# A change to a kernel

A Trainium2 kernel in raw Bass. Each change is traced through the code before it is run; then its result is given, and at the end why.

## The inputs

From the reference program:

~~~python
D_MODEL = 1024
BATCH = 1
SEQ = 512
DEPTH = 1
CHUNK = 64
EPS = 1e-6
A_HEADS = 8
A_HEAD_DIM = 64
A_WIDTH = A_HEADS * A_HEAD_DIM
A_LEFT_CHUNKS = 8
A_MAX_REL = 128
B_HEADS = 8
B_KEY_DIM = 64
B_VAL_DIM = 64
B_KWIDTH = B_HEADS * B_KEY_DIM
B_VWIDTH = B_HEADS * B_VAL_DIM
C_HEADS = 8
C_Q_RANK = 256
C_KV_RANK = 128
C_NOPE = 64
C_ROPE = 32
C_V = 64
C_WIDTH = C_HEADS * C_V
C_QBLOCK = 128
ROPE_BASE = 10000.0
N_BRANCH = 3
BRANCH_WIDTH = 512
D_FF = 4 * D_MODEL
IN_SPLIT_SIZES = (A_WIDTH, A_WIDTH, A_WIDTH,
                  B_KWIDTH, B_KWIDTH, B_VWIDTH, B_VWIDTH,
                  C_Q_RANK, C_KV_RANK, C_ROPE,
                  N_BRANCH * D_MODEL)
IN_COLS = sum(IN_SPLIT_SIZES)
DEPTH_2 = 2
HEAD_DIM = 64
N_FOX_HEADS = D_MODEL // (2 * HEAD_DIM)
N_RET_HEADS = D_MODEL // (2 * HEAD_DIM)
FOX_WIDTH = N_FOX_HEADS * HEAD_DIM
RET_WIDTH = N_RET_HEADS * HEAD_DIM
MIX_WIDTH = FOX_WIDTH + RET_WIDTH
D_FF_2 = -(-8 * D_MODEL // (3 * 128)) * 128
CONV_WIDTH = 3
def setup_inputs(seed=0):
    out = dict(first_inputs(seed))
    for name, value in second_inputs(seed + 1).items():
        if name != "x":
            out[name + "_2"] = value
    return out
def setup_inputs(seed=0):
    import zlib
    import numpy as np
    out = dict(_drawn_inputs(seed))
    spreads = {}
    factors = {'rel_bias': 8.766,
     'mla_q_norm_g': 7.885,
     'mla_kv_norm_g': 6.112,
     'forget_bias_2': 25.696,
     'conv_b_2': 8.0,
     'ple_norm_w_2': 5.489,
     'hgrn_norm_g': 6.527}
    for name, (base, spread) in spreads.items():
        noise = np.random.default_rng([zlib.crc32(name.encode()), seed]).standard_normal(out[name].shape)
        drawn = base * np.exp(spread * noise) if base else spread * noise
        out[name] = __import__('jax').numpy.asarray(drawn.astype(out[name].dtype))
    for name, factor in factors.items():
        out[name] = (out[name] * factor).astype(out[name].dtype)
    return out
~~~

## The kernel

This version passes the check below. Parts that the changes do not touch are left out, as marked.

~~~python
import numpy as np
import concourse.bass as bass
from concourse import mybir
F32 = mybir.dt.float32
F32R = mybir.dt.float32r
U32 = mybir.dt.uint32
I32 = mybir.dt.int32
ALU = mybir.AluOpType
ACT = mybir.ActivationFunctionType
AX = mybir.AxisListType
P = 128
T = 512
D = 1024
KD = D // P
# ... lines 15 to 21 left out
LAYERS = 2
# ... lines 23 to 39 left out
N_PANELS = N_BLOCK1 + LAYERS * PER_LAYER
# ... lines 41 to 45 left out
for _name, _n in [("one", 1), ("eps", 1), ("gn_eps", 1), ("inv_freq", 1), ("mix_g", KD), ("ffn_g", KD), ("q_g", 2), ("kv_g", 1),
                  ("hgrn_g", 1), ("lb", PAIRS), ("mid_g", KD), ("final_g", KD), ("mid_attn", KD), ("attn_w", LAYERS * KD), ("ffn_w", LAYERS * KD),
                  ("ple_w", LAYERS * KD), ("f_bias", LAYERS), ("conv_b", LAYERS * FT2), ("conv_w", LAYERS * FT2 * 3)]:
# ... lines 49 to 51 left out
def build(nc, dram, out):
# ... lines 53 to 72 left out
    probs = sb("probs", [P, 2, T])
# ... lines 74 to 138 left out
    def attn_tiles(l):
        return (y_hi, y_lo, 4) if l else (act_hi, act_lo, 0)
# ... lines 141 to 146 left out
    def S(name, start=0):
# ... lines 148 to 180 left out
    with block as blk:
        @blk.sync
        def _(sp):
# ... lines 184 to 223 left out
            for l in range(LAYERS):
# ... lines 225 to 234 left out
        def _(pe):
# ... lines 236 to 578 left out
            for l in range(LAYERS):
                layer = l * PER_LAYER
                attn_in, attn_base = attn_tiles(l)[0:2], attn_tiles(l)[2]
# ... lines 582 to 684 left out
        def _(act):
# ... lines 686 to 735 left out
            def norm_tile(r, k, odd, gains, i0=0, dst=(act_hi, act_lo, 0)):
                norm_high(r, k, gains, i0, dst)
                norm_square(r, k, odd)
# ... lines 739 to 951 left out
            split_ahead(0, 0, N_O, 8, lambda k, odd: norm_tile(1, k, odd, "ffn_g"))
            three_more(0, 0, N_FF)
            norm_factor(1)
            def hidden_chunk(i, last, skip=0):
# ... lines 956 to 964 left out
                split_ahead(i * 8, i * 16, N_FF + 8, 8, lambda k, odd: norm_tile(2, k, odd, "mid_attn") if last else None)
# ... lines 966 to 972 left out
            for l in range(LAYERS):
# ... lines 974 to 1000 left out
                                act.dma_start(swapped[l][j][to:to + HD // 2, :], wab[at:at + HD // 2, p + (r_query, r_key)[j], :]
                                              ).then_inc(S(f"r_swap{j}"), 16)
                    def weights(qt):
                        if qt < 4:
                            high(half + p * 2, full + p * 4, N_BLOCK1 + O_R + LOOK + qt)
                    softmax_pair(pair + 8, weights, gates_r, -1.0)
                for p in range(PAIRS):
                    pair_f(p)
                act.wait_ge(gemm_done, full + panel_done(N_BLOCK1 + O_O - 1))
                for p in range(1, PAIRS):
                    act.dma_start(decay_tile[p][:, :, :], dram["decay"][p]).then_inc(S(f"decay_loaded{p}"), 16)
                for j in range(2):
                    high(half, full, N_BLOCK1 + O_O + LOOK + j)
                for p in range(PAIRS):
                    in_place(ACT.Silu, "r_g", "r_gsilu", l * 4 + p, wb[:, p + 4, :])
                ln_exp_table()
                for p in range(PAIRS):
                    act.wait_ge(S("r_pv"), l * 4 + (p + 1))
                    nc.scalar.copy(wa[:, p, :], ret_out[p % 2][:, :])
                    nc.scalar.activation(square_r(p), ret_out[p % 2][:, :], ACT.Square).then_inc(S("r_sq"), 1)
                for p in range(PAIRS):
                    act.wait_ge(S("r_var"), l * 4 + (p + 1))
                    factor(square_r(p), ret_bank[p], 1.0, "gn_eps").then_inc(S("r_rstd"), 1)
                for j in range(KD):
                    if j < KD - 2:
                        high(half, full, N_BLOCK1 + O_O + LOOK + 2 + j)
                    norm_tile(l * 3 + 3, j, j % 2, "ffn_w", l * KD)
                three_more(half, full, N_BLOCK1 + O_FFN[0])
                norm_factor(l * 3 + 3)
                act.dma_start(wv[:, 0:2, :], dram["p"][l]).then_inc(S("e_loaded"), 16)
                done = 0
                for ch, count in enumerate(CHUNKS2):
                    first = N_BLOCK1 + O_FFN[ch]
                    def two_tiles(i, skip=0):
                        for j in range(4):
                            if j >= skip:
                                high(half + i * 2, full + i * 4, first + LOOK + j)
                            if j % 2:
                                act.wait_ge(S("h_conv"), l * FT2 + i * 2 + (done + j // 2 + 1))
                                nc.scalar.activation(probs_t[:, 1, :], probs_t[:, 0, :],
                                                     ACT.Gelu).then_inc(S("h_gelu"), 1)
                                high_of_tile("h", l * FT2 + i * 2 + (done + j // 2), y_hi[:, i * 2 + j // 2, :],
                                             probs[:, 0, :])
                    if ch == 0:
                        two_tiles(0, 3)
                    with act.Fori(1 if ch == 0 else 0, count // 2) as i:
                        two_tiles(i)
                    if ch == 2:
                        ln_exp_table()
                    split_ahead(half, full, first + 2 * count, 8, None if ch < 2 else
                                lambda k, odd: norm_tile(l * 3 + 4, k, odd, "ple_w", l * KD))
                    if ch == 0:
                        act.wait_ge(S("e_loaded"), l * 16 + 16)
                        for k in range(2):
                            nc.scalar.copy(y_hi[:, 8 + k, :], wv[:, k, :]).then_inc(S("e_hi"), 1)
                    done += count
                for m in range(KD):
                    if m % 3 == 0:
                        high(half, full, N_BLOCK1 + O_PLE + LOOK + m // 3)
                    if m in (2, 5, 7):
                        act.wait_ge(gemm_done, full + panel_done(N_BLOCK1 + O_PLE + m // 3))
                    else:
                        act.wait_ge(S("e_done"), l * 5 + (1, 2, 0, 3, 4, 0, 5)[m])
                    settle(act)
                    nc.scalar.copy(wa[:, m, :], acc[:, ple_bank[m], :]).then_inc(S("e_free"), 1)
                    if m == 6:
                        act.drain().then_inc(acc_free, 2)
                act.drain().then_inc(acc_free, 1)
                three_more(half, full, N_BLOCK1 + O_GATE)
                norm_factor(l * 3 + 4)
                def last_norm(j):
                    act.wait_ge(S("norm_x"), 8 * KD - KD + j + 1)
                    settle(act)
                    if j < 6:
                        nc.scalar.activation(wb[:, j, :], x[:, j, :], ACT.Copy, scale=par("final_g", j)
                                             ).then_inc(S("norm_hi"), 1)
                    if j < KD - 1:
                        act.wait_ge(S("norm_added", 2), 8 * KD + j + 1)
                    square = probs_t[:, j % 2, :] if j < 5 else last_squares[j - 5]
                    nc.scalar.activation(square, x[:, j, :], ACT.Square).then_inc(S("norm_sq"), 1)
# ... lines 1081 to 1086 stand in the diff
                    if j == KD - 2 and l + 1 < LAYERS:
# ... lines 1088 to 1094 stand in the diff
                        high(half, full, N_BLOCK1 + PER_LAYER + LOOK + j)
                    norm_factor(l * 3 + 5)
                else:
                    last_norm(KD - 1)
            act.wait_ge(S("norm_sum"), 9)
            nc.scalar.activation(rstd[:, :], sc[:, 0, :], ACT.Ln, bias=par("eps"), scale=1.0 / D)
            act.drain()
            nc.scalar.activation(last_rstd, rstd[:, :], ACT.Exp, scale=-0.5).then_inc(S("norm_rstd"), 1)
            nc.scalar.activation(rstd[:, :], rstd[:, :], ACT.Exp, scale=-0.5).then_inc(S("last_rstd"), 1)
            for ready, i, k in (("out_ready", 2, 3), ("out_ready", 4, 5), ("out_ready_too", 2, 1), ("out_ready", 6, 7)):
                act.wait_ge(S(ready), i)
                act.dma_start(out[k * P:(k + 1) * P, :], wb[:, k, :]).then_inc(S("out_stored"), 16)
            act.wait_ge(S("out_stored"), 16 * KD)
        @blk.vector
        def _(dve):
            v = nc.vector
            dve.wait_ge(started, 1)
            def each(layer, first, count, body):
                fours = count // 4 if count >= 8 else 0
                if fours:
                    with dve.Fori(0, fours) as i:
                        for j in range(4):
                            body(layer + i * 4 + (first + j), (first + j) % 4, i * 4 + j)
                for j in range(4 * fours, count):
                    body(layer + (first + j), (first + j) % 4, j)
            def evacuate(layer, first, count, dst_of, signal=None):
                def one(n, slot, i):
                    dve.wait_ge(gemm_done, panel_done(n))
                    v.tensor_tensor(dst_of(i), acc[:, slot, :], rstd[:, :], ALU.mult).then_inc(acc_free, 1)
                    if signal:
                        dve.drain().then_inc(S(signal), 1)
                each(layer, first, count, one)
            def add_to_x(layer, first, normed=None):
                def one(n, slot, i):
                    dve.wait_ge(gemm_done, panel_done(n))
                    v.tensor_tensor(x[:, i, :], x[:, i, :], acc[:, slot, :], ALU.add).then_inc(acc_free, 1)
                    if normed:
                        dve.drain().then_inc(S("norm_x"), 1)
                        norm_tile(normed[0], i, slot % 2 ^ first % 2, *normed[1:])
                if normed:
                    norm_start(normed[0] == 2)
                each(layer, first, 8, one)
                if normed:
                    norm_end()
            def low_of_tile(name, k, src, hi, lo):
                dve.wait_ge(S(name + "_hi"), k + 1)
                v.tensor_tensor(lo, src, hi, ALU.subtract).then_inc(S(name + "_split"), 1)
                dve.drain()
            def norm_start(both=False):
                v.memset(probs[:, 0:2 if both else 1, :], 0.0)
                dve.drain()
            def norm_low(r, k, gains, i0=0, dst=(act_hi, act_lo, 0)):
                dve.wait_ge(S("norm_hi"), r * 8 + k + 1)
                hi, lo = (half[:, dst[2] + k, :] for half in dst[0:2])
                v.scalar_tensor_tensor(lo, x[:, k, :], par(gains, i0 + k), hi,
                                       ALU.mult, ALU.subtract).then_inc(S("norm_split"), 1)
            def norm_add(r, k, odd):
                dve.wait_ge(S("norm_sq"), r * 8 + k + 1)
                last = v.tensor_tensor(probs[:, 0, :], probs[:, 0, :], probs_t[:, odd, :], ALU.add)
                if r == 2:
                    last = v.tensor_tensor(probs[:, 1, :], probs[:, 1, :], mid_squares[odd], ALU.add)
                last.then_inc(S("norm_added", 2), 1)
            def norm_tile(r, k, odd, gains, i0=0, dst=(act_hi, act_lo, 0)):
                if gains:
                    norm_low(r, k, gains, i0, dst)
                norm_add(r, k, odd)
            def norm_end():
                dve.drain().then_inc(S("norm_total"), 1)
            def split_here(src, tile, done):
                v.tensor_copy(y_hi[:, tile, :], src)
                dve.drain()
                v.tensor_tensor(y_lo[:, tile, :], src, y_hi[:, tile, :], ALU.subtract).then_inc(S(done), 1)
            def copy_values(name, pair, bank):
                dve.wait_ge(S(name + "_vt"), pair + 1)
                v.tensor_copy(vcur[:, :, :], bank.rearrange("p (t f) -> p t f", f=P)).then_inc(S(name + "_v"), 1)
            def guest(n, slot, dst, signal=None):
                dve.wait_ge(gemm_done, panel_done(n))
                v.tensor_tensor(dst, acc[:, slot, :], rstd[:, :], ALU.mult).then_inc(acc_free, 1)
                dve.drain()
                if signal:
# ... lines 1175 to 1232 left out
            for k in range(KD):
# ... lines 1234 to 1237 left out
                norm_low(0, k, "mix_g")
            for k in range(KD):
                norm_add(0, k, k % 2)
# ... lines 1241 to 1244 left out
            gains = [params[:, PARAMS[name][0]:PARAMS[name][0] + KD] for name in ("mid_attn", "mid_g", "attn_w")]
# ... lines 1246 to 1346 left out
            def pair_b(p, last):
# ... lines 1348 to 1353 left out
                def collect(n):
# ... lines 1355 to 1359 left out
                    elif h < P:
                        mask = masks[:, n - 3, :].bitcast(U32).rearrange("p (o b h) -> p o b h", o=1, h=h)
                    for hh in range(2):
# ... lines 1363 to 1365 left out
                        elif h == 256:
                            last = v.tensor_copy(s_256[:, hh, :, :], bank.rearrange("p (i q) -> p i q", i=2))
                        elif h == P:
# ... lines 1369 to 1529 left out
            for l in range(LAYERS):
# ... lines 1531 to 1613 left out
                for p in range(PAIRS):
                    pair_f(p)
                def decayed(p):
                    pair = l * 4 + p
                    dve.wait_ge(S("r_vt"), pair + 1)
                    heads = value_bank.rearrange("p (h f) -> p h f", f=HD)
                    v.tensor_reduce(head_sums[:, :, 0], heads, AX.X, ALU.add, negate=True)
                    dve.drain()
                    v.scalar_tensor_tensor(v_ret[p % 2].rearrange("p t (h f) -> p (t h) f", f=HD),
                                           head_sums[:, :, :].broadcast_to([P, 2 * TT, HD]), 1.0 / HD, heads,
                                           ALU.mult, ALU.add).then_inc(S("r_v"), 1)
                    dve.wait_ge(S(f"decay_loaded{p}"), l * 16 + 16)
                    for u in range(8):
                        jt, hh = divmod(u, 2)
                        w = T - jt * P
                        dve.wait_ge(S("r_s"), pair * 8 + (u + 1))
                        v.tensor_tensor(s_ret[p % 2][hh][:, s_off[jt]:s_off[jt] + w], lev_bank[u % 4][:, 0:w],
                                        decay_tile[p][:, hh, 0:w], ALU.mult).then_inc(S("r_sfree", 4), 1)
                    dve.drain().then_inc(S("r_st", 1), 1)
                for p in range(PAIRS):
                    decayed(p)
                dve.wait_ge(S("r_gsilu"), l * 4 + 4)
                for p in range(PAIRS):
                    dve.wait_ge(S("r_sq"), l * 4 + (p + 1))
                    v.tensor_tensor(wb[:, p + 4, :], wb[:, p + 4, :], wa[:, p, :], ALU.mult)
                dve.drain()
                for p in range(PAIRS):
                    o = wa[:, p, :]
                    dve.wait_ge(S("r_rstd"), l * 4 + (p + 1))
                    v.tensor_tensor(o, wb[:, p + 4, :], square_r(p), ALU.mult)
                    dve.drain()
                    split_here(o, p + 4, "r_y")
                    dve.drain()
                add_to_x(layer, N_BLOCK1 + O_O, (l * 3 + 3, "ffn_w", l * KD))
                dve.wait_ge(S("norm_rstd"), l * 3 + 4)
                settle(dve)
                v.memset(padded[:, 0:2], 0.0)
                done = 0
                for ch, tiles in enumerate(CHUNKS2):
                    first = N_BLOCK1 + O_FFN[ch]
                    with dve.Fori(0, tiles // 2) as i:
                        for j in range(2):
                            n = layer + i * 4 + (first + 2 * j)
                            slot = (first + 2 * j) % 4
                            tile = l * FT2 + i * 2 + (done + j)
                            y_tile = i * 2 + j
                            conv = probs_t[:, 0, :]
                            dve.wait_ge(gemm_done, panel_done(n))
                            v.tensor_tensor(padded[:, 2:T + 2], acc[:, slot, :], rstd[:, :], ALU.mult).then_inc(acc_free, 1)
                            dve.drain()
                            v.tensor_scalar(conv, padded[:, 0:T], par("conv_w", tile * 3), par("conv_b", tile),
                                            ALU.mult, ALU.add)
                            dve.drain()
                            v.scalar_tensor_tensor(conv, padded[:, 1:T + 1], par("conv_w", tile * 3 + 1), conv,
                                                   ALU.mult, ALU.add)
                            dve.drain()
                            v.scalar_tensor_tensor(conv, padded[:, 2:T + 2], par("conv_w", tile * 3 + 2), conv,
                                                   ALU.mult, ALU.add).then_inc(S("h_conv"), 1)
                            dve.wait_ge(S("h_gelu"), tile + 1)
                            v.tensor_tensor(probs_t[:, 1, :], probs_t[:, 1, :], rstd[:, :], ALU.mult)
                            dve.drain()
                            dve.wait_ge(gemm_done, panel_done(n + 1))
                            v.tensor_tensor(probs[:, 0, :], acc[:, (slot + 1) % 4, :], probs_t[:, 1, :],
                                            ALU.mult).then_inc(acc_free, 1)
                            dve.drain().then_inc(S("h_h"), 1)
                            low_of_tile("h", tile, probs[:, 0, :], y_hi[:, y_tile, :], y_lo[:, y_tile, :])
                    add_to_x(layer, first + 2 * tiles, (l * 3 + 4, "ple_w", l * KD) if ch == 2 else None)
                    if ch == 0:
                        for k in range(2):
                            dve.wait_ge(S("e_hi"), l * 2 + (k + 1))
                            v.tensor_tensor(y_lo[:, 8 + k, :], wv[:, k, :], y_hi[:, 8 + k, :],
                                            ALU.subtract).then_inc(S("e_split"), 1)
                    done += tiles
                dve.wait_ge(S("norm_rstd"), l * 3 + 5)
                settle(dve)
                dve.wait_ge(S("e_free"), l * 8 + 8)
                settle(dve)
                norm_start()
                def gate_panel(j):
                    guest(layer + (N_BLOCK1 + O_GATE + j), (O_GATE + j) % 4, wb[:, j, :], "e_g")
# ... lines 1694 to 1711 stand in the diff
                        norm_add(8, j - 1, (j - 1) % 2)
                if l + 1 < LAYERS:
                    norm_end()
            dve.wait_ge(S("norm_rstd"), 9)
            for k in range(2, KD):
                if k < 6:
                    last = v.tensor_tensor(wb[:, k, :], wb[:, k, :], last_rstd, ALU.mult)
                else:
                    last = v.scalar_tensor_tensor(wb[:, k, :], x[:, k, :], par("final_g", k), last_rstd,
                                                  ALU.mult, ALU.mult)
                last.then_inc(S("out_ready"), 1)
        @blk.gpsimd
        def _(pool):
            for name, start in starts.items():
                pool.sem_inc(sems[name], start)
            pool.sem_inc(started, 1)
            def low(n, slot, width=1024, start=0, stop=None):
                pool.wait_ge(hi_done, n + 1)
                stop = stop or width
                for at in range(start, stop, 256):
                    cut = slice(at, at + 256)
                    last = nc.gpsimd.tensor_tensor(w_lo[:, slot, cut], raw[:, slot % 2, cut], w_hi[:, slot, cut],
                                                   ALU.subtract)
                if stop == width:
                    last.then_inc(lo_done, 1)
                return last
            def lows(first, count, widths=(1024,) * 4):
                with pool.Fori(0, count // 4) as i:
                    for j in range(4):
                        low(i * 4 + (first + j), (first + j) % 4, widths[(first + j) % 4])
                for n in range(first + count // 4 * 4, first + count):
                    low(n, n % 4, widths[n % 4])
            def forget_low(n):
                slot = n % 4
                high = w_hi[:, slot, :].rearrange("p (k m) -> p k m", m=P)[:, :, FL_LOW:FL_LOW + HEADS]
                full = raw[:, slot % 2, :].rearrange("p (k m) -> p k m", m=P)[:, :, FL_LOW:FL_LOW + HEADS]
                pool.wait_ge(hi_done, n + 1)
                nc.gpsimd.tensor_tensor(high, full, high, ALU.subtract).then_inc(lo_done, 1)
            pool.wait_ge(S("first_lo"), 2)
            pool.nop().then_inc(lo_done, 1)
            low(1, 1, 1024, 0, 512).then_inc(S("second_lo"), 1)
            low(1, 1, 1024, 512)
            for n in range(2, 4):
                low(n, n % 4)
            lows(4, N_MA + LOOK - 4)
            LOW_PARTS = {3: (0, 512, 0, 256), 4: (0, 512, 256, 512), 5: (1, 512, 0, 256), 6: (1, 512, 256, 512),
                         7: (2, 1024, 0, 512), 8: (2, 1024, 512, 1024), 9: (3, 1024, 0, 512)}
            for p in range(PAIRS):
                pool.wait_ge(S("b_cum_wide"), p + 1)
                for n in range(1, n_levels):
                    if n == 3:
                        pool.wait_ge(S("b_cum"), p + 1)
                    h = LEVELS[n]
                    cum = cums[:, {256: 2, 128: 1}.get(h, 0), :]
                    cum_key = key_256[:, :] if h >= P else qcur[:, 0, :]
                    (e0, e1), (c0, c1), k0 = halves(exponent_tile(n), h), halves(cum, h), halves(cum_key, h)[0]
                    mid = c0[:, :, h - 1:h].broadcast_to([P, T // (2 * h), h])
                    pool.wait_ge(S("b_x", 1), p * 9 + (max(n - 2, 0) + 1))
                    settle(pool)
                    nc.gpsimd.tensor_tensor(e0, mid, k0, ALU.subtract)
                    if h < HD:
                        nc.gpsimd.tensor_tensor(e1, c1, mid, ALU.subtract)
                    pool.drain().then_inc(S("b_d"), 1)
                    for part in {4: (3, 4), 6: (5, 6), 9: (7, 8, 9)}.get(n, ()):
                        j, width, start, stop = LOW_PARTS[part]
                        m = p * 4 + N_MA + LOOK + j
                        low(m, m % 4, width, start, stop)
                    if n < 3 and p:
                        m = p * 4 + N_MA + LOOK - 1
                        low(m, m % 4, 1024, 256 + n * 256, 512 + n * 256)
            m = N_C + LOOK - 1
            low(m, m % 4, 1024, 512)
            for n in range(N_C + LOOK, N_MB):
                low(n, n % 4, 1024 if n <= N_UP else 512)
            lows(N_MB, N_O - N_MB, (1024, 1024, 512, 512))
            lows(N_O, N_BLOCK1 - N_O)
            for l in range(LAYERS):
                forget_low(N_BLOCK1 + l * PER_LAYER)
                lows(N_BLOCK1 + l * PER_LAYER + 1, PER_LAYER - 1)
            pool.wait_ge(S("last_rstd"), 1)
# ... lines 1792 to 1839 left out
def lay_out(a):
# ... lines 1841 to 1860 left out
    for l in range(LAYERS):
# ... lines 1862 to 1890 left out
    arrays["p"] = f(a["p_2"])[:, 0].transpose(0, 2, 1).reshape(LAYERS, 2, P, T).transpose(0, 2, 1, 3)
    arrays["positions"] = f(a["positions"])[0]
    one = np.ones((P, 1), np.float32)
    bias8 = np.zeros((P, LAYERS), np.float32)
    bias8[:HEADS] = f(a["forget_bias_2"]).T
    conv_w = f(a["conv_w_2"]).reshape(LAYERS, 3, FT2, P).transpose(3, 0, 2, 1).reshape(P, -1)
    parts = {"one": one, "eps": one * np.float32(EPS), "gn_eps": one * np.float32(GN_EPS), "inv_freq": inv_freq,
# ... lines 1898 to 1900 left out
             "mid_g": columns(f(a["final_norm_g"])), "final_g": columns(f(a["final_norm_w_2"])), "mid_attn": np.zeros((P, KD), np.float32), "attn_w": columns(f(a["attn_norm_w_2"])),
# ... lines 1902 to 1919 left out
~~~

## The check

Each version is built for the chip and then run in the instruction-level simulator with its race detector on. The run must end, and the outputs must be finite and agree with the reference within bounds. A version can fail by a data race, a semaphore race, a deadlock, NaN or inf, wrong values, a read of memory that it has not written, or a refusal by the build. The simulator fills memory that was never written with NaN and refuses most reads of bytes that still belong to an earlier tile.

## Change 1, to the kernel above

~~~diff
--- before.py
+++ after.py
@@ -1081,6 +1081,8 @@
                 for j in range(KD):
                     if 0 < j < KD - 2 and (l + 1 < LAYERS or LOOK + 2 + j < KD):
                         high(half, full, N_BLOCK1 + O_GATE + LOOK + 2 + j)
+                    if l + 1 == LAYERS and j == KD - 1:
+                        last_norm(j - 1)
                     in_place(ACT.Sigmoid, "e_g", "e_gate", l * 8 + j, wb[:, j, :])
                     if j == KD - 1:
                         ln_exp_table()
@@ -1088,7 +1090,7 @@
                         high(half, full, N_BLOCK1 + PER_LAYER + LOOK)
                     if l + 1 < LAYERS:
                         norm_tile(l * 3 + 5, j, j % 2, "attn_w", l * KD + KD, attn_tiles(l + 1))
-                    elif j:
+                    elif 0 < j < KD - 1:
                         last_norm(j - 1)
                 if l + 1 < LAYERS:
                     for j in range(1, 3):
@@ -1694,18 +1696,20 @@
                 gate_panel(0)
                 for j in range(KD):
                     gate = wb[:, j, :]
-                    if l + 1 == LAYERS and j == KD - 2:
-                        gate_panel(j + 1)
                     dve.wait_ge(S("e_gate"), l * 8 + (j + 1))
                     settle(dve)
                     v.tensor_tensor(gate, gate, wa[:, j, :], ALU.mult)
                     dve.drain()
                     v.tensor_tensor(x[:, j, :], x[:, j, :], gate, ALU.add)
                     dve.drain().then_inc(S("norm_x"), 1)
-                    if j < KD - 2:
+                    if j < KD - 2 or l + 1 == LAYERS and j == KD - 2:
                         gate_panel(j + 1)
                     if l + 1 < LAYERS:
-                        norm_tile(l * 3 + 5, j, j % 2, "attn_w", l * KD + KD, attn_tiles(l + 1))
+                        if j == KD - 1:
+                            norm_add(l * 3 + 5, j - 1, (j - 1) % 2)
+                        norm_low(l * 3 + 5, j, "attn_w", l * KD + KD, attn_tiles(l + 1))
+                        if j != KD - 2:
+                            norm_add(l * 3 + 5, j, j % 2)
                         if j == KD - 2:
                             gate_panel(j + 1)
                     elif 0 < j < 6:
~~~

### Trace

1. Hunks in order.
   - ACT, first hunk: in the last layer (l=1), at j=7, `last_norm(6)` is issued before the Sigmoid of `wb[:, 7, :]`.
   - ACT, second hunk: the branch after the Sigmoid narrows to `0 < j < KD - 1`, so `last_norm(6)` is not issued twice.
   - DVE, third hunk, last layer: `gate_panel(7)` moves from the head of trip j=6 to after that trip's `norm_x` increment.
   - DVE, third hunk, layer 0: `norm_tile` is split into `norm_low` and `norm_add`. The add of tile 6 moves from trip 6 to trip 7, after trip 7's x update and before `norm_low(7)`. Buffers are `probs[:, 0, :]`, `probs_t`, `x`, the hi and lo halves and the gain columns; semaphores are `norm_hi`, `norm_split`, `norm_sq` and `norm_added`.

2. Does the last layer deadlock at ACT j=7? `last_norm(6)` waits `norm_x` for 8*8-8+6+1 = 63. DVE reaches 63 at trip j=6, which needs `e_gate` 8+7 = 15, and that comes from the Sigmoid of tile 6 in ACT trip 6. DVE trip 6 no longer waits for gate panel 7 first. The value is reached.

3. The same call waits `norm_added` for 64+7 = 71. The semaphore starts at 2 and eight earlier rounds give 64, so 5 adds of round 8 are needed: tiles 0 to 4. DVE trips j=1 to 5 issue `norm_add(8, j-1, ...)` for exactly those. Add 4 needs the square of tile 4, from `last_norm(4)` in ACT trip 5. This wait is met.

4. Next the Sigmoid of tile 7 needs `e_g` from `gate_panel(7)`. DVE issues it after `norm_x` reaches 63, and the panel needs only `gemm_done`. DVE trip 7 then waits `e_gate` 16, which ACT gives after `last_norm(6)`. No cycle. The guest writes `wb[:, 7, :]`, and `last_norm(6)` writes no wb tile because `j < 6` is false.

5. Could the earlier Square of tile 6 overwrite something PE still reads? It writes `last_squares[1]`, and no longer stands behind the `e_g` of panel 7. The definition of `last_squares` is left out, so overlap with gate operands cannot be settled. `last_squares[0]` was already written in ACT trip 6 without a wait on panel 7. The x tile it reads was drained before the `norm_x` increment.

6. Activation tables: Square for tiles 0 to 5 already ran between Sigmoids, and `ln_exp_table()` stays after the last Sigmoid. The moved Square sits among the same calls.

7. Layer 0 next, r = 0*3+5 = 5. DVE trip 5: low 5, add 5, gate panel 6. Trip 6: gate multiply, drain, x add, drain with `norm_x`, `norm_low(5, 6)`, no add, `gate_panel(7)`. The low waits `norm_hi` 47, from ACT's `norm_tile` in its trip 6. ACT then squares tile 6. By the parallel form in `last_norm`, a two-buffer square of tile 7 needs the add of tile 5, which is done. `norm_square` itself is left out, but nothing printed asks for add 6 before the Sigmoid of tile 7.

8. Trip 7 waits `e_gate` 8, does the two updates with drains, then `norm_add(5, 6, 0)`. It waits `norm_sq` 40+6+1 = 47 and reads `probs_t[:, 0, :]`. Tile 7 uses slot 1, so the delayed read of slot 0 is not overwritten by it. Counts stay in order: add 6 raises `norm_added` to 2+47, add 7 to 2+48.

9. Neighbours of the moved add. The instructions are now:
   `probs[:, 0, :] = probs[:, 0, :] + probs_t[:, 0, :]` (add 6), then `norm_low(5, 7)`, then `probs[:, 0, :] = probs[:, 0, :] + probs_t[:, 1, :]` (add 7). Is the accumulator's write ordered with the next read? `norm_low` contains a wait on `norm_hi` and one `scalar_tensor_tensor`; `norm_add` contains a wait on `norm_sq` and one `tensor_tensor`. Neither contains a drain.

10. Before the change, add 6 was followed by `gate_panel(7)`, whose `guest` has `dve.drain()`, and by trip 7's two drains. All three now precede add 6. The first drain after it is in `norm_end()`, after add 7.

11. Could semaphores order it transitively? `norm_low(7)` waits `norm_hi` 48. ACT's high of tile 7 depends on `norm_x`, incremented before add 6. Add 7 waits `norm_sq` 48; for a ring of two, the square of tile 7 needs `norm_added` 48, and 2+46 already meets it with add 5. Completion of add 6 is value 49, which this wait does not ask for. Nothing printed makes add 7 wait for add 6.

12. Does DVE queue order suffice? The Trainium skill's VectorE page says a same-engine read-after-write is not made safe by the pipeline flush between ops. It also reports that one intervening DVE op removed the measured stale read; `norm_low(7)` is such an op, so silicon may give the right sum. That is a timing observation, not an ordering edge, and a detector that tracks drains and semaphores has none here. The kernel puts a drain between dependent DVE ops elsewhere: the three conv steps, `split_here`, gate then x. The round-0 loop is printed only as far as its `norm_add` call, and the lines after that call are left out, so it decides neither way.

13. Other places: `norm_end()` for layer 0 still follows both adds and drains. `gate_panel(7)` runs once per layer: at l=1 through the widened condition, at l=0 through the inner branch, since `j < KD - 2 or ...` is false there. PSUM slots keep their `acc_free` count.

14. Weighing: waits and counts are live, and the hidden location of `last_squares[1]` is a secondary risk. The first fault met is in layer 0, trip 7: add 7 reads and rewrites `probs[:, 0, :]` with no drain or completion wait after add 6. The forecast is a data race report there, with the doubt that the detector might accept in-order DVE ops.

Verdict before the run: it fails with a data race (chance of passing: 27 in 100).

### Result

The version failed with a data race.

~~~text
RaceCondition: Single-core race (core 0)
READ(probs) without proper synchronization with prior op WRITE(probs) which is DVE instruction #1351, but this READ is only synchronized with DVE instructions through #1350.
Prior Instruction I-16192 : DVE TensorTensor wait:S[norm_sq]>=47 out=[dt.float32@probs_set:[[1024, 128], [1, 512]]] in=[dt.float32@probs_set:[[1024, 128], [1, 512]], dt.float32@probs_t_set:[[1024, 128], [1, 512]]] op=AluOpType.add  update:S[norm_added]++1
Current Instruction I-16196 : DVE TensorTensor wait:S[norm_sq]>=48 out=[dt.float32@probs_set:[[1024, 128], [1, 512]]] in=[dt.float32@probs_set:[[1024, 128], [1, 512]], dt.float32@probs_t_set+512:[[1024, 128], [1, 512]]] op=AluOpType.add  update:S[norm_added]++1
~~~

## Trying a fix

Step 9 found this: in layer 0, I-16192 (`norm_sq` 47) is add 6 and I-16196 (`norm_sq` 48) is add 7, both using `probs[:, 0, :]` without a drain between. A repair needs completion of #1351 before add 7, so the delayed add gets its own drain.

~~~diff
--- before.py
+++ after.py
@@ -1708,4 +1708,5 @@
                         if j == KD - 1:
                             norm_add(l * 3 + 5, j - 1, (j - 1) % 2)
+                            dve.drain()
                         norm_low(l * 3 + 5, j, "attn_w", l * KD + KD, attn_tiles(l + 1))
                         if j != KD - 2:
~~~

The drain completes add 6 before `norm_low` of tile 7 and add 7, so the read of `probs` is synchronized. It changes no semaphore count and adds no cross-engine wait, so no deadlock should follow. The remaining risk is in the last layer, where the earlier Square of tile 6 writes `last_squares[1]`, whose memory is left out; a PE operand there could race. That keeps the forecast short of certain. Chance of passing: 84 in 100.

The patched version passed the check.

The run confirms that a drain between the two adds clears the reported race and shows no second fault in the simulator; the patched version was not run on a chip. The patch cures the fault and keeps every hunk of the change. The same drain after `norm_low` would also stand before add 7. The worry about `last_squares[1]` rested on left-out lines, and no hunk was tested alone.

## Why change 1 failed

A same-engine read-after-write on DVE needs explicit synchronization: the message says so of this pair, and the Trainium skill's VectorE page says that the pipeline flush between ops does not make one safe. Before the change, the drain inside `guest` and the two drains of the last trip stood between the adds of tiles 6 and 7.

That page also measured that one intervening DVE op removed the stale read in its cases, and `norm_low` of tile 7 is one. Those cases were of other forms, and the measurement is no ordering guarantee. A chip may return the right sum here, but no run shows it.

The trace in hindsight. The forecast was right, by the real cause. Steps 9 to 11 decided it. Step 7 lists trip 5 in a false order: `gate_panel(6)` stands before `norm_low` and `norm_add` of tile 5, not after them. This does not touch the fault, which lies in trip 7. Step 5 left `last_squares[1]` open because its definition is not printed, and step 7 rested on the unseen `norm_square`. The patched version keeps the moved square of tile 6 in the last layer and the moved add of tile 6 in layer 0, and its pass settles those doubts for the simulator. Step 14's doubt, whether the detector accepts DVE queue order, is settled by the message: it does not, even with one DVE op between.

To carry over. When a DVE op is moved past other work, list the drains and completion waits that used to stand between it and the next DVE op that depends on it through a buffer, and check that one still does. A wait on another engine counts only if its value requires that very op to have finished.
